# A change to a kernel

A Trainium2 kernel in raw Bass. Each change is traced through the code before it is run; then its result is given, and at the end why.

## The inputs

From the reference program:

~~~python
D_MODEL = 1024
BATCH = 1
SEQ = 2048
DEPTH = 1
CHUNK = 64
EPS = 1e-6
NEG = -1e30
A_HEADS = 8
A_KV_HEADS = 2
A_HEAD_DIM = 64
A_WINDOW = 128
A_WIN_CHUNKS = A_WINDOW // CHUNK
B_HEADS = 8
B_HEAD_DIM = 64
B_KV_RANK = 128
IDX_HEADS = 8
IDX_DIM = 64
TOPK_MAX = 256
Q_BLOCK = 128
REL_BUCKETS = 32
REL_MAX_DIST = 128
N_BIAS_HEADS = A_HEADS + B_HEADS
D_FF = ((-(-8 * D_MODEL // 3)) + 255) // 256 * 256
A_Q_W = A_HEADS * A_HEAD_DIM
A_KV_W = A_KV_HEADS * A_HEAD_DIM
B_Q_W = B_HEADS * B_HEAD_DIM
IDX_Q_W = IDX_HEADS * IDX_DIM
SPLITS = [A_Q_W, A_KV_W, A_KV_W, B_Q_W, B_KV_RANK, IDX_Q_W, IDX_DIM, IDX_HEADS, D_MODEL, D_MODEL]
D_IN = sum(SPLITS)
kernel_name = "hybrid_swa_sink_dsa_gated_trunk"
_drawn_inputs = setup_inputs
def setup_inputs(seed: int = 0) -> dict:
    key = jax.random.key(seed)
    ks = jax.random.split(key, 20)
    f32 = jnp.float32
    def nrm(k, shape, scale):
        return jax.random.normal(k, shape, f32) * scale
    def gain(k, shape):
        return 1.0 + 0.02 * jax.random.normal(k, shape, f32)
    return {
        "x": jax.random.normal(ks[0], (BATCH, SEQ, D_MODEL), f32),
        "norm1_g": gain(ks[1], (DEPTH, D_MODEL)),
        "w_in": nrm(ks[2], (DEPTH, D_MODEL, D_IN), D_MODEL ** -0.5),
        "rel_bias": nrm(ks[3], (REL_BUCKETS, N_BIAS_HEADS), 0.5),
        "sinks": nrm(ks[4], (DEPTH, A_HEADS), 0.5),
        "kv_norm_g": gain(ks[5], (DEPTH, B_KV_RANK)),
        "w_uk": nrm(ks[6], (DEPTH, B_KV_RANK, B_HEAD_DIM), B_KV_RANK ** -0.5),
        "w_uv": nrm(ks[7], (DEPTH, B_KV_RANK, B_HEAD_DIM), B_KV_RANK ** -0.5),
        "w_branch_a": nrm(ks[8], (DEPTH, A_Q_W, D_MODEL), A_Q_W ** -0.5),
        "w_branch_b": nrm(ks[9], (DEPTH, B_Q_W, D_MODEL), B_Q_W ** -0.5),
        "w_out": nrm(ks[10], (DEPTH, D_MODEL, D_MODEL), D_MODEL ** -0.5),
        "norm2_g": gain(ks[11], (DEPTH, D_MODEL)),
        "w_ffn_gate": nrm(ks[12], (DEPTH, D_MODEL, D_FF), D_MODEL ** -0.5),
        "w_ffn_up": nrm(ks[13], (DEPTH, D_MODEL, D_FF), D_MODEL ** -0.5),
        "w_ffn_down": nrm(ks[14], (DEPTH, D_FF, D_MODEL), D_FF ** -0.5),
        "norm_f_g": gain(ks[15], (D_MODEL,)),
    }
def setup_inputs(seed=0):
    import zlib
    import numpy as np
    out = dict(_drawn_inputs(seed))
    spreads = {}
    factors = {'norm1_g': 5.125, 'sinks': 8.0, 'kv_norm_g': 8.0, 'norm2_g': 3.851, 'norm_f_g': 2.862}
    for name, (base, spread) in spreads.items():
        noise = np.random.default_rng([zlib.crc32(name.encode()), seed]).standard_normal(out[name].shape)
        drawn = base * np.exp(spread * noise) if base else spread * noise
        out[name] = __import__('jax').numpy.asarray(drawn.astype(out[name].dtype))
    for name, factor in factors.items():
        out[name] = (out[name] * factor).astype(out[name].dtype)
    return out
~~~

## The kernel

This version passes the check below. Parts that the changes do not touch are left out, as marked.

~~~python
import numpy as np
import concourse.bass as bass
from concourse import mybir
from contextlib import ExitStack
P = 128
ROWS = 512
JT = ROWS // P
HEADS, HD = 8, 64
KVH = 2
NEG = -1e30
EPS = 1e-6
LOWEST = -3e38
SLOTS = 8
# ... lines 14 to 20 left out
    def made(self, sem, key, by=1):
        self.now[sem.name] = self.now.get(sem.name, 0) + by
        self.seen[(sem.name, key)] = self.now[sem.name]
        return by
    def n(self, sem, key):
        return self.known.get((sem.name, key), 1)
def trunk_program(nc, io, known):
# ... lines 28 to 30 left out
    SEQ, D = x.shape[1], x.shape[2]
    DFF = io["w_ffn_gate"].shape[2]
    NB = SEQ // ROWS
    KT = D // P
    ET = HEADS * HD // P
# ... lines 36 to 38 left out
    PARTS = [range(a, min(a + SLOTS, FT)) for a in range(0, FT, SLOTS)]
    C = Count(known)
    n, made = C.n, C.made
    w_in = io["w_in"][0]
    COL = dict(aq=0, ak=512, av=640, bq=768, lat=1280, iq=1408, ikw=1920, gate=1992)
    with ExitStack() as ctx:
# ... lines 45 to 57 left out
        IDENT = new("IDENT", [P, P], f32)
# ... lines 59 to 61 left out
        WHI = [new(f"WHI{i}", [P, SLOTS, P], f32r) for i in range(2)]
        WLO = [new(f"WLO{i}", [P, SLOTS, P], f32r) for i in range(2)]
# ... lines 64 to 72 left out
        G1, G2 = (new(s, [P, KT], f32) for s in ("G1", "G2"))
        GKV, SINK = new("GKV", [P, 1], f32), new("SINK", [P, HEADS], f32)
        IW = new("IW", [P, JT, HEADS], f32)
        SS, SQA, SQB, SQC = (new(s, [P, JT], f32) for s in ("SS", "SQA", "SQB", "SQC"))
        CNT, NEED = (new(s, [P, JT], f32) for s in ("CNT", "NEED"))
# ... lines 78 to 123 left out
        LGRING = [4 * SEQ * 3 // (2 * w) for w in LGWIDTH]
# ... lines 125 to 137 left out
        XH = at("XH", [P, JT, D], f32, r1)
        X1 = at("X1", [P, JT, D], f32, r1 + 16384)
# ... lines 140 to 146 left out
        H2hi, H2lo = at("H2hi", [P, KT, ROWS], f32r, rQ), at("H2lo", [P, KT, ROWS], f32r, rM)
        GL = at("GL", [P, 2, 2, ROWS], f32, rM)
        M1 = at("M1", [P, 2, ROWS], f32, rM + 8192)
        MGhi, MGlo = at("MGhi", [P, KT, ROWS], f32r, r3), at("MGlo", [P, KT, ROWS], f32r, r3 + 16384)
# ... lines 151 to 153 left out
        def sem(name):
            return ctx.enter_context(nc.semaphore(name))
# ... lines 156 to 161 left out
        w_hi, w_split = sem("w_hi"), sem("w_split")
        bank_full, logits_full, trans_full = sem("bank_full"), sem("logits_full"), sem("trans_full")
# ... lines 164 to 166 left out
        var_ready, std_ready, rinv_ready = sem("var_ready"), sem("std_ready"), sem("rinv_ready")
        h_ready, h_hi, h_split = sem("h_ready"), sem("h_hi"), sem("h_split")
# ... lines 169 to 186 left out
        inverted, fold_set = sem("inverted"), sem("fold_set")
        pt_hi, pt_ready = sem("pt_hi"), sem("pt_ready")
        o_step, o_ready, ot_ready = sem("o_step"), sem("o_ready"), sem("ot_ready")
        oh_ready, os_ready = sem("oh_ready"), [sem(f"os_ready{s}") for s in range(2)]
        gated, merged, m_hi, m_split = sem("gated"), sem("merged"), sem("m_hi"), sem("m_split")
# ... lines 192 to 197 stand in the diff
        near_turned, near_hi, near_ready, near_valued = (sem(s) for s in ("near_turned", "near_hi", "near_ready", "near_valued"))
        near_copied, near_summed, near_inverted = sem("near_copied"), sem("near_summed"), sem("near_inverted")
        near_back, near_scaled, near_out, near_kept = (sem(s) for s in ("near_back", "near_scaled", "near_out", "near_kept"))
        tabb_in, vb_in, comb_ready = sem("tabb_in"), sem("vb_in"), sem("comb_ready")
        out_done = [sem(f"out_done{j}") for j in range(JT)]
        LOW4 = [t[:, h * ROWS:(h + 1) * ROWS] for t in LP for h in range(2)]
        PLACES = BANK + LOW4
        def bank(key):
            return PLACES[C.known.get(("place", key), 0)]
        def in_tiles(t):
            return t[:, :].rearrange("p (e q) -> p e q", e=4)
        def rows_bank(stage, b, half, j):
            return bank((*stage, b, half, j))
        def rows_job(stage, b, half, q, j):
            return (*stage, b, half, q) if j == JT - 1 else (*stage, b, half, q, j)
        def scores_bank(u, c):
            return bank(("lg", u)) if u[0:2] == (0, "b") else logits((u, c))
# ... lines 215 to 218 left out
        def weights(w, rows, c0, width=P):
            return w[rows[0] * P:(rows[-1] + 1) * P, c0:c0 + width].rearrange("(k p) c -> p k c", p=P)
        def proj_jobs(b, kind, tiles, width=P):
# ... lines 222 to 245 left out
        JOBS = [job for b in range(NB) for job in projections(b)] + [job for b in range(NB) for job in output_jobs(b)]
        SECOND = [("av", 0), ("ak", 0)] + [("aq", m) for m in range(ET)] + [("bq", m) for m in range(ET)]
# ... lines 248 to 272 left out
        def groups(b, kind, p):
            tiles = key_tiles(b, kind, p // 4)[0]
# ... lines 275 to 288 left out
        def pieces(u, c, cw):
            tiles = key_tiles(u[0], u[1], u[2])[0]
# ... lines 291 to 302 left out
        def score_times(b):
            times = [first_at(b, "a", p) - 9 for p in range(PAIRS)] if b == 0 else []
            masks, ring, k = mask_times(b)[len(times):], 2 if b else 4, 0
            for p in range(PAIRS):
                for _, u, _ in pair_heads(b, "b", p):
                    for c, w in chunks_of(u):
                        count = len(halves(c, w))
# ... lines 310 to 314 left out
        def exp_times(b):
            times = [first_at(b, "a", p) - 4 for p in range(PAIRS)] if b == 0 else []
            for p in range(PAIRS):
                i, count = first_at(b, "b", p), len(groups(b, "b", p))
# ... lines 319 to 363 left out
        def score_share(b, s):
            first, end = 5, len(SECOND) - 2 if b + 1 < NB else len(SECOND) - 8
# ... lines 366 to 388 left out
        def _(sp):
# ... lines 390 to 414 left out
            def spill(key):
                kind, b, m = key
                rows = slice(b * ROWS, (b + 1) * ROWS)
# ... lines 418 to 505 left out
            def first_attention(t):
                if t == 22:
                    load_tables()
                if t == 23:
                    sp.wait_ge(mask_ready, n(mask_ready, (0, JT - 1)))
                    sp.wait_ge(bank_full, n(bank_full, ("iwt", NB - 1)))
# ... lines 512 to 535 left out
            for i, (key, src) in enumerate(JOBS):
# ... lines 537 to 542 left out
                if i >= 2:
                    sp.wait_ge(w_split, i - 1)
# ... lines 545 to 553 left out
                if key == ("br", b, 1, 1):
                    last = units(b, "b")[-1]
                    sp.wait_ge(masked, n(masked, (last, chunks_of(last)[-1][0])))
                    for m in range(2):
                        for s in range(2):
                            made(gate_first[m][s], b, 16)
                            sp.dma_start(GL[:, m, s, :], io["gates"][b, s * KT + m]).then_inc(gate_first[m][s], 16)
                if b + 1 < NB:
                    if key[0] == "br" and key[3] and key[2] < KT:
                        sp.wait_ge(bank_full, n(bank_full, ("br", b, 0, 0)))
                        load_scores(b + 1, key[2] // 2)
                    q = near_load(b, key)
                    if q is not None:
                        load_near(b + 1, q)
                    q = near_values_load(b, key)
                    if q is not None:
                        if q == 0:
                            sp.wait_ge(bank_full, n(bank_full, ("x2t", b, KT - 1)))
                        load_near_values(b + 1, q)
                    if key == ("fu", b, FT - 1):
                        sp.wait_ge(near_valued, n(near_valued, (b + 1, PAIRS - 1)))
                        load_table(1, TABB, tabb_in, b + 1)
                    if key == ("fd", LAST, b, 0, 2):
                        sp.wait_ge(bank_full, n(bank_full, ("fu", b, FT - 1)))
                        load_keys(b + 1, 0)
                        load_keys(b + 1, 1)
# ... lines 580 to 584 left out
                if key == ("fg", b, LAST + 2):
                    sp.wait_ge(bank_full, n(bank_full, rows_job(("fd", PARTS[-2][0]), b, 1, len(PARTS[-2]) // 2 - 1, JT - 1)))
                    made(gf_in, b, 16)
                    sp.dma_start(GFB[:, :], io["norm_f_g"].partition_broadcast(P)).then_inc(gf_in, 16)
                if key == ("fd", LAST, NB - 1, 1, len(PARTS[-1]) // 2 - 1):
                    for j in range(JT):
                        sp.wait_ge(y_ready, n(y_ready, (NB - 1, j)))
                        sp.dma_start(out[0, (NB - 1) * ROWS + j * P:(NB - 1) * ROWS + (j + 1) * P, :], X1[:, j, :]
# ... lines 593 to 596 left out
        def _(pool):
            def attend(b, first_job):
# ... lines 599 to 612 left out
                def combine(i):
                    u = units(b, "b")[i]
                    _, _, j, h0 = u
                    tiles = key_tiles(b, "b", j)[0]
# ... lines 617 to 620 left out
                    nc.gpsimd.tensor_tensor(COMB[i % 4][:, BAND - v:BAND], mask_of(b)[:, j, tiles * P - v:tiles * P],
                                            TABB[:, h0, BAND - v:BAND], ALU.subtract).then_inc(comb_ready, made(comb_ready, u))
                def lower_near(i):
                    u = units(b, "a")[i]
                    nc.gpsimd.tensor_scalar(NM[:, i % 4, :], MX[:, i % 4, :], -1.0, None, ALU.mult).then_inc(negmax, made(negmax, u))
# ... lines 626 to 656 left out
                if b == 0:
                    pool.wait_ge(ident_in, 16)
                    nc.gpsimd.tensor_tensor(FOLD[:, :], IDENT[:, 0:HD], IDENT[:, HD:P], ALU.add).then_inc(fold_set, 1)
# ... lines 660 to 679 left out
            def split(i):
                src = JOBS[i][1]
                k, width = (src.shape[1], src.shape[2]) if src.shape[2] <= P else (SLOTS, P)
                raw = WRAW[i % 2][:, 0:k, 0:width]
                hi, lo = WHI[i % 2][:, 0:k, 0:width], WLO[i % 2][:, 0:k, 0:width]
                pool.wait_ge(w_in_sem[i % 2], 16 * (i // 2 + 1))
                if i >= 2:
                    pool.wait_ge(bank_full, n(bank_full, JOBS[i - 2][0]))
# ... lines 688 to 696 stand in the diff
        def _(pe):
            rings = dict(bank=[(0,), (1,), (2,), (3,)], pair=[(0,), (1,), (2,)], values=[(0,)], trans=[(1,), (2,), (3,)],
                         low=[(4,), (5,), (6,), (7,)], logits=[(4, 5), (6, 7)], near_scores=[(4, 5)], near_turn=[(6,)],
                         near_values=[(7,)], near_back=[(3,)])
            taken, owner = {kind: 0 for kind in rings}, {}
            job_no = [0]
            def take(kind, sem_, key, use):
                places = rings[kind][taken[kind] % len(rings[kind])]
                taken[kind] += 1
                for done, what in [owner[i] for i in places[0:1] + tuple(i for i in places[1:] if owner.get(i) != owner.get(places[0]))
                                   if i in owner]:
                    pe.wait_ge(done, n(done, what))
                for i in places:
                    owner[i] = (sem_, key)
                C.seen[("place", use)] = places[0]
                return PLACES[places[0]] if len(places) == 1 else LP[places[0] // 2 % 2]
            def three(dst, whi, wlo, mhi, mlo, first, last):
                nc.tensor.matmul(dst, whi, mhi, start=first, stop=False)
                nc.tensor.matmul(dst, whi, mlo, start=False, stop=False)
                return nc.tensor.matmul(dst, wlo, mhi, start=False, stop=last)
            def job(mhi, mlo, release, ready=None, todo=None, owed=0, beside=None, ring="bank"):
                i = job_no[0]
                key, src = JOBS[i]
                job_no[0] += 1
                k, width = src.shape[1], src.shape[2]
                dst = take(ring, *release, key)[0:width, :]
                pe.wait_ge(w_split, i + 1)
                for s in range(k):
                    if ready is not None:
                        pe.wait_ge(ready[0], n(ready[0], (*ready[1], s)))
                    if beside is not None:
                        beside(s)
                    last = three(dst, WHI[i % 2][:, s, 0:width], WLO[i % 2][:, s, 0:width], mhi[:, s, :], mlo[:, s, :],
                                 s == 0, s == k - 1)
                    for _ in range(owed * (s + 1) // k - owed * s // k):
                        next(todo)
                last.then_inc(bank_full, made(bank_full, key))
            def branch(b, m, s, beside=None):
                i = job_no[0]
                job_no[0] += 1
                hi, lo = (w[i % 2][:, :, :].rearrange("p (k s) c -> p k (s c)", k=ET) for w in (WHI, WLO))
                for c in range(2):
                    dst = take("bank" if m or s else "low", *((m_split, (b, m + c)) if s else (gated, (b, m + c, s))),
                               ("br", b, m + c, s))
                    if c == 0:
                        pe.wait_ge(w_split, i + 1)
                    for e in range(ET):
                        if m + c == 0:
                            pe.wait_ge(os_ready[s], n(os_ready[s], (b, e)))
                        if beside is not None:
                            beside(c * ET + e)
# ... lines 748 to 757 stand in the diff
                        hi, lo = (w[i % 2][:, :, :].rearrange("p (k s) c -> p k (s c)", k=2) for w in (WHI, WLO))
                        pe.wait_ge(w_split, i + 1)
                        for j in range(JT):
                            r = slice(j * P, (j + 1) * P)
                            for kk in range(2):
                                s = 2 * q + kk
                                if half == 0 and j == 0:
                                    pe.wait_ge(ready, n(ready, (b, part[s])))
                                last = three(dst[j][:, :], shi[:, s, r], slo[:, s, r], hi[:, kk, :], lo[:, kk, :],
                                             s == 0, s == len(part) - 1)
                            if j == JT - 1 or q == len(part) // 2 - 1:
                                last.then_inc(bank_full, made(bank_full, rows_job(stage, b, half, q, j)))
                            if half and (q, j) >= (len(part) // 2 - 2, 2):
                                next(beside, None)
# ... lines 772 to 779 stand in the diff
                            hi, lo = (t[w][:, :, :].rearrange("p (k s) c -> p k (s c)", k=2) for t in (WHI, WLO))
                            for kk in range(2):
                                s = 2 * q + kk
                                last = three(dst[j][:, :], shi[:, s, r], slo[:, s, r], hi[:, kk, :], lo[:, kk, :],
# ... lines 784 to 789 stand in the diff
                    yield
                    pe.wait_ge(ready, n(ready, (*key[1:], k)))
                    last = nc.tensor.matmul(dst, ONES[:, :], squares[:, k, :], start=(k == 0),
                                            stop=(k == squares.shape[1] - 1))
                last.then_inc(logits_full, made(logits_full, key))
                yield
            pe.wait_ge(const_first, 48)
            for s in range(2):
                dst = take("bank", ftab_ready, s, ("ft", s))
                nc.tensor.matmul(dst[0:HEADS, 0:FTW], RELB[:, s * HEADS:(s + 1) * HEADS], HOT[:, FTW * s:FTW * (s + 1)],
                                 start=True, stop=True).then_inc(bank_full, made(bank_full, ("ft", s)))
            pe.wait_ge(ones_set, 1)
            def score(b):
                pe.wait_ge(q_ready, n(q_ready, (b, "iq", ET - 1, 1)))
                pe.wait_ge(k_ready, n(k_ready, (b, "ki", 1)))
                for _, j, h, c, w in score_units(b):
                    dst = take("logits", relu_ready, (b, j, h, c), ("idx", b, j, h, c))
# ... lines 807 to 813 left out
            def project(b):
                if b == 0:
                    pe.wait_ge(ident_in, 16)
                def turn(k):
                    dst = take("low", h_split, (b, 0, k), ("xt", b, k))
                    for j in range(JT):
                        if k == 0 and b == 0 and j % 2:
                            pe.wait_ge(act_scaled, j // 2 + 1)
                        elif k == 0:
                            pe.wait_ge(x_scaled, n(x_scaled, (b, j)))
                        last = nc.tensor.transpose(dst[:, j * P:(j + 1) * P], XN[:, j, k * P:(k + 1) * P], IDENT[:, :])
                    last.then_inc(bank_full, made(bank_full, ("xt", b, k)))
# ... lines 826 to 874 left out
            def attend(b):
                def queries_keys():
                    if b == 0:
                        pe.wait_ge(a_in, n(a_in, (b, 4)))
                    for u in units(b, "a") if b == 0 else []:
                        _, _, j, h0 = u
                        tiles, first = key_tiles(b, "a", j)
# ... lines 882 to 892 left out
                    for u in units(b, "b"):
                        _, _, j, h0 = u
                        tiles = key_tiles(b, "b", j)[0]
# ... lines 896 to 917 left out
                def values(kind, p, g):
                    key = (b, kind, p, g)
                    tiles, first = key_tiles(b, kind, p // 4)
# ... lines 921 to 934 left out
                def turn_back(kind, q):
                    dst = take("trans", o_ready, (b, kind, q), ("x", b, kind, q))
                    pe.wait_ge(x_copied, n(x_copied, (b, kind, q)))
                    for h in range(4):
                        last = nc.tensor.matmul(dst[:, h * HD:(h + 1) * HD], XV[q % 2][:, h, :], FOLD[:, :], start=True, stop=True,
                                                skip_group_check=True)
# ... lines 941 to 974 left out
            def near(b, part_no, h):
                for q in NEAR[part_no] if b < NB else ():
# ... lines 977 to 985 left out
                    _, turn, value, turn_next = near_after(q)
# ... lines 987 to 1008 left out
                    if since == 15:
# ... lines 1010 to 1012 left out
                        for i in range(4):
                            last = nc.tensor.matmul(dst[:, i * HD:(i + 1) * HD], NXV[:, i, :], FOLD[:, :], start=True, stop=True,
                                                    skip_group_check=True)
                        last.then_inc(near_back, made(near_back, (b, q)))
                    if since == 18:
                        dst = take("near_back", near_kept, (b, q), ("near o", b, q))
                        for e in range(2):
                            last = nc.tensor.transpose(dst[:, e * P:(e + 1) * P],
                                                       NON[:, 2 * e:2 * e + 2, :].rearrange("p h d -> p (h d)"), IDENT[:, :])
                        last.then_inc(near_out, made(near_out, (b, q)))
            for b in range(NB):
                project(b)
            ahead = [iter(())]
            for b in range(NB):
                for _ in ahead[0] if b else attend(b):
                    pass
                for m in range(0, KT, 2):
# ... lines 1030 to 1059 stand in the diff
                    if part is PARTS[-1] and b + 1 < NB:
                        ahead[0] = attend(b + 1)
                        rows(("fd", part[0]), b, FFhi, FFlo, part, ff_split, ahead[0])
                    else:
                        rows(("fd", part[0]), b, FFhi, FFlo, part, ff_split)
        @block.scalar
        def _(act):
            SCALE = HD ** -0.5
            def full(key):
                act.wait_ge(bank_full, n(bank_full, key))
                return bank(key)
# ... lines 1071 to 1086 left out
            act.dma_start(IDENT[:, :], io["ident"]).then_inc(ident_in, 16)
# ... lines 1088 to 1099 left out
            def root_rows(b):
                act.wait_ge(var_ready, n(var_ready, (b, 0)))
                nc.scalar.activation(SS[:, :], SS[:, :], ACT.Sqrt).then_inc(std_ready, made(std_ready, (b, 0)))
            for i, j in enumerate((0, 2)):
# ... lines 1104 to 1106 left out
                nc.scalar.activation(XSQ[:, :], XN[:, j, :], ACT.Square, accum_out=SS[:, j:j + 1]).then_inc(act_squared, 1)
            for j in range(JT):
                act.wait_ge(dve_squared if j % 2 else act_squared, j // 2 + 1)
                nc.scalar.activation(SS[:, j:j + 1], SS[:, j:j + 1], ACT.Sqrt, bias=EPSC[:, 0:1], scale=1.0 / D
                                     ).then_inc(std_ready, made(std_ready, ("first", j)))
            act.wait_ge(rinv_ready, n(rinv_ready, "first"))
            for j in (1, 3):
                nc.scalar.activation(XN[:, j, :], XN[:, j, :], ACT.Copy, scale=SS[:, j:j + 1]).then_inc(act_scaled, 1)
            def closing(b):
                stage = ("fd", PARTS[-1][0])
                for j in range(JT):
                    act.wait_ge(rows_added, n(rows_added, (b, stage, 1, j)))
# ... lines 1119 to 1200 left out
            def near(b, part_no, h):
                for q in NEAR[part_no] if b < NB else ():
                    j, g, since = q // 2, q % 2, h - NEAR_FIRST[q]
                    if since == near_after(q)[0]:
                        act.wait_ge(near_negmax, n(near_negmax, (b, q)))
                        nc.scalar.activation(ES[:, j, 4 * g:4 * g + 4], SN[:, q % 2, :], ACT.Exp)
                        for i in range(4):
                            lg = NLG[q % 2][:, i, :]
                            last = nc.scalar.activation(lg, lg, ACT.Exp, bias=NM[:, q % 2, i:i + 1],
                                                        accum_out=RS[:, j, 4 * g + i:4 * g + i + 1])
                        last.then_inc(near_probs, made(near_probs, (b, q)))
                    for p, after in ((2 * q, near_after(q)[1]), (2 * q + 1, near_after(q)[3])):
                        if since == after:
                            act.wait_ge(near_turned, n(near_turned, (b, p)))
                            if p > 1:
                                act.wait_ge(near_valued, n(near_valued, (b, p - 2)))
                            nc.scalar.copy(NPhi[p % 2][:, :, :], in_tiles(bank(("near t", b, p)))).then_inc(near_hi, made(near_hi, (b, p)))
                    if since == 18:
                        act.wait_ge(near_out, n(near_out, (b, q)))
                        nc.scalar.copy(OTA[:, 2 * g:2 * g + 2, j * P:(j + 1) * P],
                                       in_tiles(bank(("near o", b, q)))[:, 0:2, :]).then_inc(near_kept, made(near_kept, (b, q)))
                for q in NEAR[part_no] if b < NB else ():
                    if h - NEAR_FIRST[q] == 12:
                        act.wait_ge(near_valued, n(near_valued, (b, 2 * q + 1)))
                        if q:
                            act.wait_ge(near_out, n(near_out, (b, q - 1)))
                        nc.scalar.copy(NXV[:, :, :], in_tiles(bank(("near v", b, q)))).then_inc(near_copied, made(near_copied, (b, q)))
# ... lines 1228 to 1237 left out
            def counts(b):
# ... lines 1239 to 1248 left out
                def signs(j):
# ... lines 1250 to 1252 left out
                    nc.scalar.activation(mask_of(b)[:, j, 0:w], found_at(b, j)[:, 0:w], ACT.Sign, bias=THR[:, j:j + 1].bitcast(f32),
                                         scale=-1.0, accum_out=CNT[:, j:j + 1]).then_inc(tile_signed, made(tile_signed, (b, j)))
# ... lines 1255 to 1268 left out
            def project(b):
                rows = slice(b * ROWS, (b + 1) * ROWS)
# ... lines 1271 to 1349 left out
            for b in range(NB):
                if b == 0:
                    for r in range(2):
                        act.wait_ge(gate_out[r], 16 * NB * KT)
# ... lines 1354 to 1365 left out
                for m in range(KT):
# ... lines 1367 to 1372 left out
                    nc.scalar.copy(MGhi[:, m, :], bank(("br", b, m, 1))[:, :]).then_inc(m_hi, made(m_hi, (b, m)))
# ... lines 1374 to 1376 left out
                act.wait_ge(bank_full, n(bank_full, ("br", b, KT - 1, 1)))
                for j in range(JT):
# ... lines 1379 to 1381 left out
                    act.dma_start(X1[:, j, :], x[0, b * ROWS + j * P:b * ROWS + (j + 1) * P, :]).then_inc(xr_in[j], 16)
                def square(stage, half, j):
                    act.wait_ge(rows_added, n(rows_added, (b, stage, half, j)))
                    if last_square[0] is not None:
                        act.wait_ge(rows_squared, n(rows_squared, last_square[0]))
                    last_square[0] = (b, stage, half, j)
                    nc.scalar.activation(SQJ[:, :], X1[:, j, half * ROWS:(half + 1) * ROWS], ACT.Square,
                                         accum_out=(SQB if half else SQA)[:, j:j + 1]
                                         ).then_inc(rows_squared, made(rows_squared, last_square[0]))
                def root_row(stage, which, j):
                    act.wait_ge(rows_squared, n(rows_squared, (b, stage, 1, j)))
                    nc.scalar.activation(SS[:, j:j + 1], SQB[:, j:j + 1], ACT.Sqrt, bias=SQC[:, j:j + 1], scale=1.0 / D
                                         ).then_inc(std_ready, made(std_ready, (b, which, j)))
# ... lines 1395 to 1399 left out
                def scale_row(j):
                    act.wait_ge(rinv_ready, n(rinv_ready, (b, 1, j)))
                    nc.scalar.activation(XH[:, j, ROWS:2 * ROWS], X1[:, j, ROWS:2 * ROWS], ACT.Copy, scale=SS[:, j:j + 1]
                                         ).then_inc(rows_normed[1], made(rows_normed[1], (b, j)))
                last_square = [None]
                look("wo")
                for j in range(JT):
# ... lines 1407 to 1422 stand in the diff
                        bk = full(("fg", b, i))
                        if i >= 2:
                            act.wait_ge(ff_ready, n(ff_ready, (b, i - 2)))
                        nc.scalar.activation(SL[:, i % 2, :], bk[:, :], ACT.Silu).then_inc(silu_ready, made(silu_ready, (b, i)))
                        near(b + 1, part_no, at_ + 2)
                        near(b + 1, part_no, at_ + 3)
                        act.wait_ge(ff_ready, n(ff_ready, (b, i)))
                        nc.scalar.copy(FFhi[:, i - part[0], :], bank(("fu", b, i))[:, :]).then_inc(ff_hi, made(ff_hi, (b, i)))
                        near(b + 1, part_no, at_ + 4)
                        next(found, None)
                        near(b + 1, part_no, at_ + 5)
# ... lines 1434 to 1436 left out
                    if part is PARTS[-1]:
                        for half in range(D // ROWS):
                            if half and b + 1 == NB:
# ... lines 1440 to 1453 left out
        def _(dve):
            SCALE = HD ** -0.5
            def full(key):
                dve.wait_ge(bank_full, n(bank_full, key))
                return bank(key)
            def reciprocal_std(which, key, width):
# ... lines 1460 to 1464 left out
                nc.vector.reciprocal(RV[:, :], RV[:, :]).then_inc(rinv_ready, made(rinv_ready, which))
                dve.wait_ge(rinv_ready, n(rinv_ready, which))
            def scaled_rows(b):
# ... lines 1468 to 1472 left out
                nc.vector.reciprocal(SS[:, :], SS[:, :]).then_inc(rinv_ready, made(rinv_ready, (b, 0)))
                dve.wait_ge(rinv_ready, n(rinv_ready, (b, 0)))
# ... lines 1475 to 1491 left out
            def search(b):
# ... lines 1493 to 1502 left out
                def count(some, threshold, op):
# ... lines 1504 to 1573 left out
            def attend(b):
                def masks():
# ... lines 1576 to 1591 left out
                    ring = LGRING[b] // 2
# ... lines 1593 to 1659 left out
            def near(b, part_no, h):
                for q in NEAR[part_no] if b < NB else ():
                    j, g, since = q // 2, q % 2, h - NEAR_FIRST[q]
                    hs = slice(4 * g, 4 * g + 4)
                    if since == 1:
                        if q > 1:
                            dve.wait_ge(near_turned, n(near_turned, (b, 2 * q - 3)))
                        dve.wait_ge(near_scored, n(near_scored, (b, q)))
                        for i in range(4):
                            last = nc.vector.tensor_tensor_reduce(
                                NLG[q % 2][:, i, :], logits(("near s", b, q))[:, i * BAND:(i + 1) * BAND], TABA[:, 4 * g + i, :], 1.0,
                                SINK[:, 4 * g + i:4 * g + i + 1], ALU.add, ALU.max, MX[:, q % 2, i:i + 1])
                        last.then_inc(near_masked, made(near_masked, (b, q)))
                        dve.wait_ge(near_masked, n(near_masked, (b, q)))
                        nc.vector.tensor_tensor(SN[:, q % 2, :], SINK[:, hs], MX[:, q % 2, :], ALU.subtract)
                        nc.vector.tensor_scalar(NM[:, q % 2, :], MX[:, q % 2, :], -1.0, None, ALU.mult
                                                ).then_inc(near_negmax, made(near_negmax, (b, q)))
                    for p, after in ((2 * q, near_after(q)[1]), (2 * q + 1, near_after(q)[3])):
                        if since == after:
                            dve.wait_ge(near_hi, n(near_hi, (b, p)))
                            nc.vector.tensor_tensor(NPlo[p % 2][:, :, :], in_tiles(bank(("near t", b, p))),
                                                    NPhi[p % 2][:, :, :].bitcast(f32), ALU.subtract
                                                    ).then_inc(near_ready, made(near_ready, (b, p)))
                    if since == 10:
                        dve.wait_ge(near_probs, n(near_probs, (b, q)))
                        nc.vector.tensor_tensor(RS[:, j, hs], RS[:, j, hs], ES[:, j, hs], ALU.add
                                                ).then_inc(near_summed, made(near_summed, (b, q)))
                        dve.wait_ge(near_summed, n(near_summed, (b, q)))
                        nc.vector.reciprocal(RS[:, j, hs], RS[:, j, hs]).then_inc(near_inverted, made(near_inverted, (b, q)))
                    if since == 15:
                        dve.wait_ge(near_back, n(near_back, (b, q)))
                        dve.wait_ge(near_inverted, n(near_inverted, (b, q)))
                        x = bank(("near x", b, q))[:, 0:4 * HD].rearrange("p (h d) -> p h d", h=4)
                        nc.vector.tensor_tensor(NON[:, :, :], x, RS[:, j, hs].unsqueeze(2).to_broadcast([P, 4, HD]), ALU.mult
                                                ).then_inc(near_scaled, made(near_scaled, (b, q)))
# ... lines 1695 to 1719 left out
            def project(b):
# ... lines 1721 to 1734 left out
                rows = slice(b * ROWS, (b + 1) * ROWS)
# ... lines 1736 to 1812 left out
            for b in range(NB):
# ... lines 1814 to 1823 left out
                def finish_rows(b, js):
                    if js[0] == 0:
                        dve.wait_ge(gf_in, n(gf_in, b))
                        dve.wait_ge(std_ready, n(std_ready, (b, 2, JT - 1)))
                        nc.vector.reciprocal(SS[:, :], SS[:, :]).then_inc(rinv_ready, made(rinv_ready, (b, 2, JT - 1)))
                        dve.wait_ge(rinv_ready, n(rinv_ready, (b, 2, JT - 1)))
# ... lines 1830 to 1832 left out
                for m, s in BRANCHES:
# ... lines 1834 to 1837 left out
                    dve.wait_ge(bank_full, n(bank_full, ("br", b, m, s)))
# ... lines 1839 to 1845 left out
                    nc.vector.tensor_tensor(bk[:, :], bk[:, :], GL[:, m % 2, s, :], ALU.mult).then_inc(gated, made(gated, (b, m, s)))
# ... lines 1847 to 1849 left out
                    nc.vector.tensor_tensor(MGlo[:, m, :], bk[:, :], MGhi[:, m, :].bitcast(f32), ALU.subtract
                                            ).then_inc(m_split, made(m_split, (b, m)))
                    if b and m in (1, 3):
                        finish_rows(b - 1, (m - 1, m))
                def add_row(stage, before, half, q, j):
                    dve.wait_ge(bank_full, n(bank_full, rows_job(stage, b, half, q, j)))
                    if before is None:
                        dve.wait_ge(xr_in[j], n(xr_in[j], b))
                    else:
                        dve.wait_ge(rows_added, n(rows_added, (b, before, half, j)))
                    c = X1[:, j, half * ROWS:(half + 1) * ROWS]
                    nc.vector.tensor_tensor(c, rows_bank(stage, b, half, j)[:, :], c, ALU.add
                                            ).then_inc(rows_added, made(rows_added, (b, stage, half, j)))
                def half_mean(stage, which):
                    dve.wait_ge(rows_squared, n(rows_squared, (b, stage, 0, JT - 1)))
                    nc.vector.tensor_scalar(SQC[:, :], SQA[:, :], 1.0 / D, EPS, ALU.mult, ALU.add
                                            ).then_inc(var_ready, made(var_ready, (b, which)))
                def inverse(which, j):
                    dve.wait_ge(std_ready, n(std_ready, (b, which, j)))
                    nc.vector.reciprocal(SS[:, j:j + 1], SS[:, j:j + 1]).then_inc(rinv_ready, made(rinv_ready, (b, which, j)))
                look("wo")
                for j in range(JT):
# ... lines 1872 to 1890 stand in the diff
                        near(b + 1, part_no, h)
                    for i in part:
                        at_ = 4 * (i - part[0]) + 4
                        bk = full(("fu", b, i))
                        dve.wait_ge(silu_ready, n(silu_ready, (b, i)))
                        nc.vector.tensor_tensor(bk[:, :], bk[:, :], SL[:, i % 2, :], ALU.mult
                                                ).then_inc(ff_ready, made(ff_ready, (b, i)))
                        dve.wait_ge(ff_hi, n(ff_hi, (b, i)))
                        nc.vector.tensor_tensor(FFlo[:, i - part[0], :], bk[:, :], FFhi[:, i - part[0], :].bitcast(f32),
                                                ALU.subtract).then_inc(ff_split, made(ff_split, (b, i)))
                        near(b + 1, part_no, at_)
                        next(found, None)
                        near(b + 1, part_no, at_ + 1)
                        near(b + 1, part_no, at_ + 2)
                        for _ in range(search_slots("ff", part, i) - 1):
                            next(found, None)
                        near(b + 1, part_no, at_ + 3)
# ... lines 1908 to 1920 left out
                if b + 1 == NB:
                    dve.wait_ge(gf_in, n(gf_in, b))
                    for j in range(JT):
                        inverse(2, j)
                        dve.wait_ge(rinv_ready, n(rinv_ready, (b, 2, j)))
# ... lines 1926 to 1928 left out
def _bucket(rel):
    starts = [8, 12, 16, 23, 32, 46, 64, 91]
    near = np.abs(rel)
    large = 7 + sum((near >= s).astype(np.int64) for s in starts)
    return np.where(rel > 0, BUCKETS // 2, 0) + np.where(near < 8, near, large)
def _constants():
# ... lines 1935 to 1941 left out
    half = P // 2
# ... lines 1943 to 1948 left out
def build(nc, shapes, known):
# ... lines 1950 to 1954 left out
    blocks, tiles = seq // ROWS, seq // P
# ... lines 1956 to 1974 left out
~~~

## The check

Each version is built for the chip and then run in the instruction-level simulator with its race detector on. The run must end, and the outputs must be finite and agree with the reference within bounds. A version can fail by a data race, a semaphore race, a deadlock, NaN or inf, wrong values, a read of memory that it has not written, or a refusal by the build. The simulator fills memory that was never written with NaN and refuses most reads of bytes that still belong to an earlier tile.

## Change 1, to the kernel above

~~~diff
--- before.py
+++ after.py
@@ -192,6 +192,7 @@
         silu_ready, ff_ready, ff_hi, ff_split = (sem(s) for s in ("silu_ready", "ff_ready", "ff_hi", "ff_split"))
         rows_added, rows_squared = sem("rows_added"), sem("rows_squared")
         rows_normed = [sem(f"rows_normed{i}") for i in range(2)]
+        late_normed = sem("late_normed")
         gf_in, y_ready = sem("gf_in"), sem("y_ready")
         near_in, near_v = sem("near_in"), [sem(f"near_v{i}") for i in range(2)]
         near_scored, near_masked, near_negmax, near_probs = (sem(s) for s in ("near_scored", "near_masked", "near_negmax", "near_probs"))
@@ -688,9 +689,16 @@
                 nc.gpsimd.tensor_scalar(hi, raw, 1.0, 1.0, ALU.mult, ALU.mult).then_inc(w_hi, 1)
                 pool.wait_ge(w_hi, i + 1)
                 nc.gpsimd.tensor_tensor(lo, raw, hi.bitcast(f32), ALU.subtract).then_inc(w_split, 1)
+            def scale_late(b):
+                for j in (2, 3):
+                    pool.wait_ge(rinv_ready, n(rinv_ready, (b, 1, j)))
+                    nc.gpsimd.tensor_scalar(XH[:, j, :], X1[:, j, :], SS[:, j:j + 1], 1.0, ALU.mult, ALU.mult
+                                            ).then_inc(late_normed, made(late_normed, (b, j)))
             for i, (key, _) in enumerate(JOBS):
                 if key[0] == "br" and key[2:] == (1, 0):
                     attend(key[1], i)
+                if key[0] == "fu" and key[2] == 0:
+                    scale_late(key[1])
                 if key[0] != "br" or key[2] > 1:
                     split(i)
         @block.tensor
@@ -748,10 +756,10 @@
                         last = three(dst[:, :], hi[:, e, c * P:(c + 1) * P], lo[:, e, c * P:(c + 1) * P], OThi[s][:, e, :],
                                      OTlo[s][:, e, :], e == 0, e == ET - 1)
                     last.then_inc(bank_full, made(bank_full, ("br", b, m + c, s)))
-            def rows(stage, b, shi, slo, part, ready, beside=iter(()), by_row=False):
+            def rows(stage, b, shi, slo, part, ready, beside=iter(()), between=None):
                 for half in range(D // ROWS):
                     dst = [take("bank" if half else "low", rows_added, (b, stage, half, j), (*stage, b, half, j)) for j in range(JT)]
-                    count = len(part) // 2 - (2 if half and by_row else 0)
+                    count = len(part) // 2 - (2 if half and between else 0)
                     for q in range(count):
                         i = job_no[0]
                         job_no[0] += 1
@@ -772,8 +780,8 @@
                     if count < len(part) // 2:
                         i = job_no[0]
                         job_no[0] += 2
-                        order = [(q, j) for q in (count, count + 1) for j in range(JT - 1)] + [(count, JT - 1), (count + 1, JT - 1)]
-                        for q, j in order:
+                        for q, j in [(count, 0), (count, 1), (count + 1, 0), (count + 1, 1),
+                                     (count, 2), (count, 3), (count + 1, 2), (count + 1, 3)]:
                             if j == 0:
                                 pe.wait_ge(w_split, i + 1 + q - count)
                             w, r = (i + q - count) % 2, slice(j * P, (j + 1) * P)
@@ -784,6 +792,8 @@
                                              False, s == len(part) - 1)
                             if q > count or j == JT - 1:
                                 last.then_inc(bank_full, made(bank_full, rows_job(stage, b, half, q, j)))
+                            if (q, j) == (count, JT - 1):
+                                between()
             def square_sums(key, squares, ready, release):
                 dst = take("logits", *release, key)[:, 0:ROWS]
                 for k in range(squares.shape[1]):
@@ -1030,30 +1040,50 @@
                     for s in range(2):
                         if m or s:
                             branch(b, m, s)
-                rows(("wo",), b, MGhi, MGlo, range(KT), m_split, by_row=True)
-                def turn(tiles):
-                    dst = [take("low", h_split, (b, 1, k), ("x2t", b, k)) for k in tiles]
-                    for j in range(JT):
-                        if tiles[0] in (0, 4):
-                            pe.wait_ge(rows_normed[tiles[0] // 4], n(rows_normed[tiles[0] // 4], (b, j)))
-                        for d, k in zip(dst, tiles):
-                            last = nc.tensor.transpose(d[:, j * P:(j + 1) * P], XH[:, j, k * P:(k + 1) * P], IDENT[:, :])
-                            if j == JT - 1:
-                                last.then_inc(bank_full, made(bank_full, ("x2t", b, k)))
-                turn([0, 1, 2, 3])
+                def turn(t):
+                    dst = [take("low", h_split, (b, 1, t, p), ("x2t", b, t, p)) for p in range(KT // 2)]
+                    for j in (2 * t, 2 * t + 1):
+                        for k in range(KT):
+                            if t == 0 and k % 4 == 0:
+                                pe.wait_ge(rows_normed[k // 4], n(rows_normed[k // 4], (b, j)))
+                            if t and k == 0:
+                                pe.wait_ge(late_normed, n(late_normed, (b, j)))
+                            c = k % 2 * 2 * P + j % 2 * P
+                            last = nc.tensor.transpose(dst[k // 2][:, c:c + P], XH[:, j, k * P:(k + 1) * P], IDENT[:, :])
+                            if j % 2 and k % 2:
+                                last.then_inc(bank_full, made(bank_full, ("x2t", b, t, k // 2)))
+                def first_gate():
+                    i = job_no[0]
+                    key = JOBS[i][0]
+                    job_no[0] += 1
+                    dst = take("pair", silu_ready, (b, 0), key)
+                    pe.wait_ge(w_split, i + 1)
+                    for t, s in [(0, s) for s in range(KT)] + [(1, s) for s in range(KT)]:
+                        if (t, s) == (0, KT - 2):
+                            turn(1)
+                        if s % 2 == 0:
+                            pe.wait_ge(h_split, n(h_split, (b, 1, t, s // 2)))
+                        if t and s in (2, 6):
+                            near(b + 1, 0, s // 4)
+                        r = slice(2 * t * P, 2 * (t + 1) * P)
+                        hi, lo = H2hi[:, s, r], H2lo[:, s, r]
+                        nc.tensor.matmul(dst[:, r], WHI[i % 2][:, s, :], hi, start=(s == 0), stop=False, skip_group_check=True)
+                        nc.tensor.matmul(dst[:, r], WHI[i % 2][:, s, :], lo, start=False, stop=False, skip_group_check=True)
+                        last = nc.tensor.matmul(dst[:, r], WLO[i % 2][:, s, :], hi, start=False, stop=(s == KT - 1),
+                                                skip_group_check=True)
+                    last.then_inc(bank_full, made(bank_full, key))
+                rows(("wo",), b, MGhi, MGlo, range(KT), m_split, between=lambda: turn(0))
                 for part_no, part in enumerate(PARTS):
                     near(b + 1, part_no, -1)
                     for i in part:
-                        def beside(s, first=4 * (i - part[0]), turning=i == 0):
-                            if turning and s < 4:
-                                turn([s + 4])
+                        def beside(s, first=4 * (i - part[0])):
                             if s in (2, 6):
                                 near(b + 1, part_no, first + s // 4)
                         def beside_up(s, first=4 * (i - part[0]) + 2):
                             if s in (2, 6):
                                 near(b + 1, part_no, first + s // 4)
                         if i == 0:
-                            job(H2hi, H2lo, (silu_ready, (b, i)), ready=(h_split, (b, 1)), beside=beside, ring="pair")
+                            first_gate()
                         else:
                             job(H2hi, H2lo, (silu_ready, (b, i)), beside=beside, ring="pair")
                         job(H2hi, H2lo, (ff_split, (b, i)), beside=beside_up, ring="pair")
@@ -1407,16 +1437,20 @@
                     square(("wo",), 0, j)
                 look("wo", None, 1)
                 load_root(1)
-                for j in range(JT):
-                    square(("wo",), 1, j)
-                    root_row(("wo",), 1, j)
-                    if j:
-                        scale_row(j - 1)
-                scale_row(JT - 1)
-                for k in range(KT):
-                    act.wait_ge(bank_full, n(bank_full, ("x2t", b, k)))
-                    nc.scalar.activation(H2hi[:, k, :], bank(("x2t", b, k))[:, :], ACT.Copy, scale=G2[:, k:k + 1]
-                                         ).then_inc(h_hi, made(h_hi, (b, 1, k)))
+                for t in range(2):
+                    for j in (2 * t, 2 * t + 1):
+                        square(("wo",), 1, j)
+                        root_row(("wo",), 1, j)
+                    if t == 0:
+                        scale_row(0)
+                        scale_row(1)
+                    r = slice(2 * t * P, 2 * (t + 1) * P)
+                    for p in range(KT // 2):
+                        act.wait_ge(bank_full, n(bank_full, ("x2t", b, t, p)))
+                        bk = bank(("x2t", b, t, p))
+                        for i, k in enumerate((2 * p, 2 * p + 1)):
+                            last = nc.scalar.activation(H2hi[:, k, r], bk[:, 2 * i * P:2 * (i + 1) * P], ACT.Copy, scale=G2[:, k:k + 1])
+                        last.then_inc(h_hi, made(h_hi, (b, 1, t, p)))
                 for part_no, part in enumerate(PARTS):
                     for i in part:
                         at_ = 4 * (i - part[0])
@@ -1872,19 +1906,33 @@
                     add_row(("wo",), None, 0, KT // 2 - 1, j)
                 look("wo", None, 1)
                 half_mean(("wo",), 1)
-                for j in range(JT + 1):
-                    if j < JT:
-                        add_row(("wo",), None, 1, KT // 2 - 1, j)
-                    if j:
-                        inverse(1, j - 1)
-                        dve.wait_ge(rinv_ready, n(rinv_ready, (b, 1, j - 1)))
-                        nc.vector.tensor_scalar(XH[:, j - 1, 0:ROWS], X1[:, j - 1, 0:ROWS], SS[:, j - 1:j], None, ALU.mult
-                                                ).then_inc(rows_normed[0], made(rows_normed[0], (b, j - 1)))
-                for k in range(KT):
-                    dve.wait_ge(h_hi, n(h_hi, (b, 1, k)))
-                    nc.vector.scalar_tensor_tensor(H2lo[:, k, :], bank(("x2t", b, k))[:, :], G2[:, k:k + 1],
-                                                   H2hi[:, k, :].bitcast(f32), ALU.mult, ALU.subtract
-                                                   ).then_inc(h_split, made(h_split, (b, 1, k)))
+                def scale_half(j):
+                    inverse(1, j)
+                    dve.wait_ge(rinv_ready, n(rinv_ready, (b, 1, j)))
+                    nc.vector.tensor_scalar(XH[:, j, 0:ROWS], X1[:, j, 0:ROWS], SS[:, j:j + 1], None, ALU.mult
+                                            ).then_inc(rows_normed[0], made(rows_normed[0], (b, j)))
+                def lower_half(t, p):
+                    r = slice(2 * t * P, 2 * (t + 1) * P)
+                    dve.wait_ge(h_hi, n(h_hi, (b, 1, t, p)))
+                    bk = bank(("x2t", b, t, p))
+                    for i, k in enumerate((2 * p, 2 * p + 1)):
+                        last = nc.vector.scalar_tensor_tensor(H2lo[:, k, r], bk[:, 2 * i * P:2 * (i + 1) * P], G2[:, k:k + 1],
+                                                              H2hi[:, k, r].bitcast(f32), ALU.mult, ALU.subtract)
+                    last.then_inc(h_split, made(h_split, (b, 1, t, p)))
+                for j in range(2):
+                    add_row(("wo",), None, 1, KT // 2 - 1, j)
+                for j in range(2):
+                    scale_half(j)
+                lower_half(0, 0)
+                lower_half(0, 1)
+                add_row(("wo",), None, 1, KT // 2 - 1, 2)
+                lower_half(0, 2)
+                add_row(("wo",), None, 1, KT // 2 - 1, 3)
+                inverse(1, 2)
+                lower_half(0, 3)
+                inverse(1, 3)
+                for p in range(KT // 2):
+                    lower_half(1, p)
                 before = ("wo",)
                 for part_no, part in enumerate(PARTS):
                     for h in range(-1, 4):
~~~

### Trace

1. Hunks in order.
 - New semaphore `late_normed`.
 - Pool: `scale_late` writes XH[:, 2..3, :] from X1 and SS, placed before `split` of ("fu", b, 0).
 - PE `rows`: `by_row` becomes the callback `between`; the order of the last two "wo" jobs changes.
 - PE: `turn(t)` writes two row tiles by eight k into four "low" banks, under keys ("x2t", b, t, p). `first_gate` computes the first gate tile in two column halves. The "x2t" turns inside `beside` go away.
 - ACT: squares, roots and H2hi copies run by halves. `scale_row` remains for j=0,1. `h_hi` keys become (b,1,t,p).
 - DVE: `scale_half`, `lower_half` and a new interleaving. `h_split` keys become (b,1,t,p).

2. `late_normed`. Only Pool increments it, through `made(late_normed, (b, j))`, twice per block. PE waits for (b,2) and (b,3) in `turn(1)`, so values 1, 2 for b=0 and 7, 8 for b=3. There is one incrementer, so no wait can be met by a foreign increment.

3. `scale_late`. It reads X1 and SS and writes XH, all SBUF fp32, with a [P,1] scalar and the immediate 1.0. No PSUM operand appears, so GpSimd may run it. Is X1 complete by then? `rinv_ready` (b,1,j) comes from `inverse`, which waits for `std_ready`, which ACT signals after squaring the second half. The first half went through `rows_added`, ACT's first squares and `half_mean`'s wait on `rows_squared`. X1 and SS are ordered. Is Pool stuck there too early? split(fg0) precedes it and needs only JOBS[fg0-2], the "wo" job q=2, which is counted at (2,3). That closes.

4. `rows`, KT=8, len(part)=8, half 1, count=2. The sequence is (2,0),(2,1),(3,0),(3,1),(2,2),(2,3), `between()`, (3,2),(3,3). w_split is awaited at (2,0) and (3,0). Rows 0 and 1 are counted at (3,0),(3,1), job 2 at (2,3), row 2 at (3,2), and job 3 with row 3 at (3,3). Each row accumulates in its own bank with stop at s=7. The "fd" calls leave `between` None, and `ahead[0]` still lands in `beside`.

5. Does `turn(0)` inside `rows` hang?
 - PE needs rows_normed[0] and [1] for j=0,1.
 - DVE: add_row 0, 1, then scale_half(0), (1). ACT: square and root_row 0, 1, then scale_row 0, 1. All of this needs only (3,0),(3,1), issued before `between`.
 - DVE then does lower_half(0,0),(0,1), fed by ACT, and add_row 2, which needs (3,2), after `turn(0)`.
 - add_row 3 precedes inverse(1,2), so ACT can square rows 2 and 3 before DVE waits for their roots. ACT reaches those squares after its four t=0 copies, which need only `turn(0)`.
 - No cycle.

6. `turn` places: four "low" banks, p=0..3, columns c = k%2*256 + j%2*128. For j=1, k=7, c is 384, ending at 512. bank_full is counted at odd j and odd k, the last of four transposes in bank p. ACT reads after that, and DVE reads after `h_hi`, so no two engines meet in one bank. `turn(1)` reuses these banks after `h_split` (b,1,0,p), given by `lower_half(0,p)`. That is ordered.

7. `first_gate`: halves [0:256] and [256:512] of one "pair" bank. t=0 runs s=0..7, then t=1. The start at t=1, s=0 clears bits for the whole bank, but not data (the Trainium skill, PSUM page). Group t=0 has finished by then, so no partial sum is lost. `turn(1)` before s=6 writes other banks. H2 reads wait for `h_split` at even s; p = s//2 covers k=2p and 2p+1. `fu` 0 runs after all eight h_split values have been seen.

8. Does `turn(1)` wait for something DVE does only later? lower_half(0,3) precedes inverse(1,3) on DVE, and Pool needs only the inverses. `near` inside the gate now runs only in t=1, after `turn(1)`, so its claims on the low places come later. No deadlock is found.

9. The removed keys. Before the change PE made ("x2t", b, k) for k=0..7 on bank_full. After it, only ("x2t", b, t, p) exists. Who still asks for the old name? SP, untouched:
 `if q == 0:`
 `sp.wait_ge(bank_full, n(bank_full, ("x2t", b, KT - 1)))`
 `load_near_values(b + 1, q)`
 Here KT-1=7, so the key is ("x2t", b, 7), which no printed line makes. Does lookup fail? `return self.known.get((sem.name, key), 1)` gives 1. bank_full passes 1 at the first "ft" matmul, so the wait is empty in blocks 0, 1 and 2.

10. What did that wait protect? ("x2t", b, 7) marked the last PE transpose reading XH, so the wait holds a DMA write off until XH has been read. The address of the near value buffer and the body of `load_near_values` are left out. The printed wait, placed exactly before q=0, is the evidence that this first load lands in XH's bytes at r1, free only after the turns.

11. Could another SP wait order it? SP waits `w_split, i - 1`, so the split of job i-2 is done; that split waited for bank_full of job i-4. With gate and up jobs alternating, fg0 is known finished only from job fg0+4, that is fg2. At fu1 (fg0+3) SP knows only job fg0-1, ("wo", b, 1, 3), which precedes `turn(1)`. At fg1 it knows only a job counted before (3,0), so `turn(0)` is unordered too. The later-block condition `if b + 1 < NB` makes this happen for b=0..2.

12. At which job is q=0 loaded? `near_values_load` is left out. The near work starts in part 0, its value results are copied at step 12 after NEAR_FIRST, and four steps pass per tile, so the values are consumed around the second or third tile. The load must come some jobs before that, which points to a job before fg2. There Pool's split of fu0 now stands behind `scale_late`. A load at fu1 or fg2 would therefore follow Pool's XH writes, since SP there has seen the split of fg1 or fu1, but at fu1 nothing orders it after PE's reads in `turn(1)`. At fu0 or fg1 it precedes even the guaranteed writes.

13. Remaining: XH's WAR with earlier tenants of r1. Pool inherits DVE's and ACT's history through `rinv_ready`, so moving the writer loses nothing there. Later SS and X1 writes follow `late_normed` through PE's bank_full. Both close.

14. Weighing. The handshakes inside the new half-tile pipeline close. The fault met first is the stale ("x2t", b, KT - 1) wait, which falls to 1 and leaves the near-value DMA unordered with the accesses to XH in `scale_late` and `turn(1)`. The race is near certain if that buffer overlaps XH and the load falls before fg2, as the surviving wait implies; both deciding lines are left out, which is the remaining doubt. The forecast is a data race.

Verdict before the run: it fails with a data race (chance of passing: 17 in 100).

### Result

The version failed with a data race.

~~~text
RaceCondition: Single-core race (core 0)
WRITE(NV0_224) without proper synchronization with prior op READ(XH_219) which is PE instruction #4829, but this WRITE is only synchronized with PE instructions through #4802. The current op is SDMA packets on HWDGE queue of SP (qSPDynamicHW) engines 0,1,2,3,4,5,6,7,8,9,10,11,12,13,14,15 (#279 on engine 0).
Prior Instruction I-10242 :  PE Matmult wait:S[late_normed]>=2 out=[dt.float32@LP1_set+128:[[1024, 128], [1, 128]]] in=[dt.float32@IDENT_49_set:[[128, 128], [1, 128]], dt.float32@XH_219_set+3072:[[4096, 128], [1, 128]]] start_tensor_calc=True stop_tensor_calc=True is_transpose=True tile_size=(128, 128) tile_position=(0, 0) 
Current Instruction I-749 :  SP DMACopy wait:S[bank_full]>=1 out=[dt.float32@NV0_224_set:[[256, 128], [128, 2], [1, 128]]] in=[dt.float32@vad_set+768:[[4096, 128], [256, 2], [1, 128]]] queue=qSPDynamicHW mode=Copy oob_is_err=True cce_op=AluOpType.bypass single_packet=False ant_dge_precooked=True  update:S[near_v0]+=16
~~~

## Trying a fix

Steps 9 to 11 found it: `S[bank_full]>=1` is the fallback for the vanished ("x2t", b, KT - 1). #4829 is `turn(1)`'s ninth transpose, after 18 gate matmuls, so #4802 ends ("wo", b, 1, 3). The wait must name the last new turn key, ("x2t", b, 1, KT // 2 - 1).

~~~diff
--- before.py
+++ after.py
@@ -570,5 +570,5 @@
                     if q is not None:
                         if q == 0:
-                            sp.wait_ge(bank_full, n(bank_full, ("x2t", b, KT - 1)))
+                            sp.wait_ge(bank_full, n(bank_full, ("x2t", b, 1, KT // 2 - 1)))
                         load_near_values(b + 1, q)
                     if key == ("fu", b, FT - 1):
~~~

The new key is counted at j=3, k=7, PE's last read of XH, and PE had already waited for both Pool writes, so the load follows every access. At the job implied by #4802, fu1, Pool has passed `scale_late`, so SP's longer wait should close no cycle. The risk is a stale name or a race in later code or in left-out lines that this stop hid; a pass is the likelier result. Chance of passing: 82 in 100.

The patched version passed the check.

The pass confirms that the new key restores the missing order and that no later printed or left-out wait fails the check. It does not prove the load's job: fu1 is inferred, since `near_values_load` is left out, and the patched version was not run on a chip. The patch cures the fault and gives up no part of the change; the load waits through `turn(1)`, whose reads it must follow. No other stale "x2t" wait is printed.

## Why change 1 failed

The rule that decides the case is in the code: a key never recorded gives 1 through `return self.known.get((sem.name, key), 1)`, so the wait still stands but orders nothing here. Before the change, `turn` recorded the old key on its last transpose, and that wait kept the DMA behind PE's reads of XH. A chip could give wrong values: the Trainium skill's overview says engines synchronize only through semaphores, so the DMA can overwrite rows before they are transposed (not run).

The trace in hindsight. Steps 9 and 11 decided it: the stale key, and what SP knows at fu1.
Step 5: "its four t=0 copies" is a wrong count: the loop over `p` issues two activations for each of four banks, so eight; the order it argues is unchanged.
Step 11: "a job counted before (3,0)" is false; job q=2 is counted at (2,3), after (3,0) and (3,1).
Step 12: "SP there has seen the split of fg1 or fu1" is false; `w_split, i - 1` covers jobs to i-2, so fu0 at fu1 and fg1 at fg2.
Step 14: unordered with the accesses "in `scale_late`" is false for a load at fu1, where the message's counts place it: fu0's split follows `scale_late` on Pool.
Steps 10 and 12 inferred the overlap and the load time, whose lines are left out; the message settles the overlap and fits a load at fu1.

To carry over. When a change renames or removes keys under which a semaphore's counts are recorded, search every engine for waits on the old key. Where the lookup has a default, such a wait can turn into one that is already met.
